# A change to a kernel

A Trainium2 kernel in Tile. Each change is traced through the code before it is run; then its result is given, and at the end why.

## The inputs

From the reference program:

~~~python
D_MODEL = 1024
BATCH = 1
SEQ = 512
DEPTH = 1
N_HEADS_A = 8
HEAD_DIM = 64
WIDTH_A = N_HEADS_A * HEAD_DIM
KV_RANK = 128
IDX_HEADS = 8
IDX_DIM = 64
TOPK_MAX = 256
N_HEADS_B = 8
WIDTH_B = N_HEADS_B * HEAD_DIM
BLOCK_Q = 128
N_BUCKETS = 32
MAX_EXACT = N_BUCKETS // 2
MAX_DISTANCE = 128
ATTN_SCALE = HEAD_DIM ** -0.5
IDX_SCALE = (IDX_HEADS ** -0.5) * (IDX_DIM ** -0.5)
N_GROUPS = 4
EXPERTS_PER_GROUP = 8
N_EXPERTS = N_GROUPS * EXPERTS_PER_GROUP
D_EXPERT = 256
TOP_K_INNER = 2
PLE_DIM = 256
EPS = 1e-6
_COLS = [
    ("q_a", WIDTH_A),
    ("c_kv", KV_RANK),
    ("q_idx", IDX_HEADS * IDX_DIM),
    ("k_idx", IDX_DIM),
    ("w_idx", IDX_HEADS),
    ("qkv_b", 3 * WIDTH_B),
    ("gate_a", D_MODEL),
    ("gate_b", D_MODEL),
]
IN_COLS = sum(c for _, c in _COLS)
kernel_name = "hybrid_dsa_stickbreak_hmoe_block"
_drawn_inputs = setup_inputs
def setup_inputs(seed: int = 0) -> dict:
    key = jax.random.key(seed)
    ks = jax.random.split(key, 24)
    f32 = jnp.float32
    def nrm(k, shape, fan_in):
        return jax.random.normal(k, shape, f32) * (fan_in ** -0.5)
    def gain(k, shape):
        return 1.0 + 0.05 * jax.random.normal(k, shape, f32)
    return {
        "x": jax.random.normal(ks[0], (BATCH, SEQ, D_MODEL), f32),
        "p": jax.random.normal(ks[1], (DEPTH, BATCH, SEQ, PLE_DIM), f32),
        "attn_norm": gain(ks[2], (DEPTH, D_MODEL)),
        "w_in": nrm(ks[3], (DEPTH, D_MODEL, IN_COLS), D_MODEL),
        "kv_norm": gain(ks[4], (DEPTH, KV_RANK)),
        "w_uk": nrm(ks[5], (DEPTH, N_HEADS_A, KV_RANK, HEAD_DIM), KV_RANK),
        "w_uv": nrm(ks[6], (DEPTH, N_HEADS_A, KV_RANK, HEAD_DIM), KV_RANK),
        "rel_bias": 0.5 * jax.random.normal(ks[7], (N_BUCKETS, N_HEADS_A), f32),
        "w_branch_a": nrm(ks[8], (DEPTH, WIDTH_A, D_MODEL), WIDTH_A),
        "w_branch_b": nrm(ks[9], (DEPTH, WIDTH_B, D_MODEL), WIDTH_B),
        "w_out": nrm(ks[10], (DEPTH, D_MODEL, D_MODEL), D_MODEL),
        "ffn_norm": gain(ks[11], (DEPTH, D_MODEL)),
        "w_r1": nrm(ks[12], (DEPTH, D_MODEL, N_GROUPS), D_MODEL),
        "b_r1": 0.01 * jax.random.normal(ks[13], (DEPTH, N_GROUPS), f32),
        "w_r2": nrm(ks[14], (DEPTH, N_GROUPS, D_MODEL, EXPERTS_PER_GROUP), D_MODEL),
        "b_r2": 0.01 * jax.random.normal(ks[15], (DEPTH, N_GROUPS, EXPERTS_PER_GROUP), f32),
        "w_gate": nrm(ks[16], (DEPTH, N_EXPERTS, D_MODEL, D_EXPERT), D_MODEL),
        "w_up": nrm(ks[17], (DEPTH, N_EXPERTS, D_MODEL, D_EXPERT), D_MODEL),
        "w_down": nrm(ks[18], (DEPTH, N_EXPERTS, D_EXPERT, D_MODEL), D_EXPERT),
        "ple_norm": gain(ks[19], (DEPTH, D_MODEL)),
        "w_ple_gate": nrm(ks[20], (DEPTH, D_MODEL, D_MODEL), D_MODEL),
        "w_ple": nrm(ks[21], (DEPTH, PLE_DIM, D_MODEL), PLE_DIM),
        "final_norm": gain(ks[22], (D_MODEL,)),
    }
def setup_inputs(seed=0):
    import zlib
    import numpy as np
    out = dict(_drawn_inputs(seed))
    spreads = {}
    factors = {'kv_norm': 3.131, 'b_r1': 8.0, 'b_r2': 6.96, 'ple_norm': 18.36}
    for name, (base, spread) in spreads.items():
        noise = np.random.default_rng([zlib.crc32(name.encode()), seed]).standard_normal(out[name].shape)
        drawn = base * np.exp(spread * noise) if base else spread * noise
        out[name] = jnp.asarray(drawn.astype(out[name].dtype))
    for name, factor in factors.items():
        out[name] = (out[name] * factor).astype(out[name].dtype)
    return out
~~~

## The kernel

This version passes the check below. Parts that the changes do not touch are left out, as marked.

~~~python
import math
from contextlib import ExitStack
import numpy as np
import concourse.bass as bass
import concourse.tile as tile
from concourse import mybir
from concourse._compat import with_exitstack
F32 = mybir.dt.float32
F32R = mybir.dt.float32r
I32 = mybir.dt.int32
AF = mybir.ActivationFunctionType
ALU = mybir.AluOpType
AX = mybir.AxisListType
PSUM = bass.MemoryType.PSUM
DRAM = bass.MemoryType.DRAM
P = 128
S = 512
D = 1024
NT = S // P
KD = D // P
H = 8
HD = 64
EPS = 1e-6
NEG = -1.0e30
MASKED = -3.0e38
TAKEN = -3.4e38
N_SEL = 128
C_QA, C_CKV, C_QI, C_KI, C_WI = 0, 512, 640, 1152, 1216
C_QB, C_KB, C_VB, C_GA = 1224, 1736, 2248, 2760
def host_consts():
    c = np.zeros((P, 1280), np.float32)
    i = np.arange(P)
    c[:, 0:128] = np.eye(P)
    c[:, 128:256] = -(i[:, None] >= i[None, :]).astype(np.float32)
    c[:, 256:384] = (i[:, None] < i[None, :]).astype(np.float32)
    c[:, 384:896] = np.arange(512)[None, :]
    d = np.maximum(255 - np.arange(384), 0)
    big = 16 + np.floor(np.log(np.maximum(d, 1) / 16.0) / math.log(8.0) * 16 + 1e-9).astype(np.int64)
    bucket = np.where(d < 16, d, np.minimum(big, 31))
    c[:32, 896:1280] = (np.arange(32)[:, None] == bucket[None, :])
    return c
@with_exitstack
def hybrid_layer_kernel(ctx: ExitStack, tc: tile.TileContext, x, p, attn_norm, w_in, kv_norm, w_uk, w_uv,
# ... lines 44 to 46 left out
    cp = ctx.enter_context(tc.tile_pool(name="const", bufs=1))
    ps = ctx.enter_context(tc.tile_pool(name="ps", bufs=1, space=PSUM))
    dr = ctx.enter_context(tc.tile_pool(name="dr", bufs=1, space=DRAM))
    turn = {"pj": 0, "at": 0, "aa": 0}
    def bank(i, name):
        return ps.tile([P, S], F32, tag=f"bank{i}", bufs=1, name=name)
    def rotate(key, first, n, name):
        turn[key] += 1
        return bank(first + turn[key] % n, name)
    def pj(name):
        return rotate("pj", 0, 2, name)
    def at(name):
        return rotate("at", 2, 5, name)
    def aa(name):
        return rotate("aa", 5, 2, name)
    def ov(name):
        return bank(7, name)
    def mm3(o, lhs, rhs, first=True, last=True):
        nc.tensor.matmul(o, lhs[0], rhs[0], start=first, stop=False)
        nc.tensor.matmul(o, lhs[0], rhs[1], start=False, stop=False)
        nc.tensor.matmul(o, lhs[1], rhs[0], start=False, stop=last)
    V = nc.vector
    def pin(made):
        traced = list(nc.cur_bb.bb.instructions)
        at_ = next(i for i in reversed(range(len(traced))) if traced[i] is made.ins)
        prev = next((i for i in reversed(traced[:at_]) if i.engine == made.ins.engine
                     and not isinstance(i, mybir.InstRegisterMove)), None)
        if prev is not None:
            tc.add_manual_dep(made.ins, prev.name,
                              mybir.DependencyInfo(mybir.DependencyClass.NoSync, mybir.DependencyReason.DATA))
        return made
    nc.scalar.preload_act_table_set("natural_log_exp_and_others")
    xin = tc.alloc_tile_pool(name="xin", bufs=4, side="right")
    xs = []
    for t in range(NT):
        xt = xin.tile([P, D], F32, name="xt")
        nc.sync.dma_start(xt, x[0, t * P:(t + 1) * P, :])
        xs.append(xt)
    cst_sb = cp.tile([P, 640], F32, name="cst_sb")
    nc.scalar.dma_start(cst_sb[:, 0:128], cst[:, 0:128])
    norms = cp.tile([32, P], F32, name="norms")
# ... lines 88 to 95 left out
    relb = cp.tile([32, H], F32, name="relb")
    negones = cp.tile([P, P], F32R, name="negones")
    V.memset(negones.bitcast(F32), -1.0)
    mhalf = cp.tile([P, 1], F32, name="mhalf")
    V.memset(mhalf, -0.5)
    gains = cp.tile([P, 32], F32, name="gains")
    negtri, strict_r, ones_r = [cp.tile([P, P], F32R, name=n) for n in ("negtri", "strict_r", "ones_r")]
    V.memset(ones_r.bitcast(F32), 1.0)
    def rstd_of(ss, dst, n, hold=lambda made: made):
        hold(V.tensor_scalar(dst, ss, 1.0 / n, EPS, op0=ALU.mult, op1=ALU.add))
        hold(nc.gpsimd.tensor_tensor(dst, dst, mhalf.to_broadcast([P, dst.shape[1]]), op=ALU.pow))
    def split(hi, lo, raw, on="act", gain=None, hold=lambda made: made):
        if on == "pool":
            hold(nc.gpsimd.tensor_scalar(hi, raw, 1.0 if gain is None else gain, 1.0, op0=ALU.mult, op1=ALU.mult))
        else:
            hold(nc.scalar.activation(hi, raw, AF.Copy, scale=1.0 if gain is None else gain))
        if gain is None:
            hold(V.tensor_sub(lo, raw, hi.bitcast(F32)))
        else:
            hold(V.scalar_tensor_tensor(lo, raw, gain, hi.bitcast(F32), op0=ALU.mult, op1=ALU.subtract))
    res = tc.alloc_tile_pool(name="res", bufs=1, reuse_waits="tile")
    prj = tc.alloc_tile_pool(name="prj", bufs=1, reuse_waits="tile")
    wpool = tc.alloc_tile_pool(name="wpool", bufs=1, reuse_waits="tile")
    AHEAD = 1
    def w_in_cols(c0, n=P, k0=0, nk=KD):
        return [(0, nk * n, dict(k=nk), w_in[0, k0 * P:(k0 + nk) * P, c0:c0 + n].rearrange("(k p) c -> p k c", p=P))]
# ... lines 122 to 124 left out
    FILLS = ([("kb", 0), ("qb", 0)] + [("v", i) for i in range(4)] + [("kb", 1), ("qb", 1), ("ckv", 0),
# ... lines 126 to 139 left out
        for b, src in ((1, w_branch_b), (0, w_branch_a)):
            plan["br", b, c] = [(0, 1024, dict(k=4), src[0, :, c * 256:(c + 1) * 256].rearrange("(k p) c -> p k c", p=P))]
    for nh in range(2):
# ... lines 143 to 149 left out
    def w_load():
        key = w_keys[w_pos[0]]
        w_pos[0] += 1
        raw = wpool.tile([P, 1024], F32, tag="wraw", bufs=3, name="wraw")
        for lo_, hi_, kw, src in plan[key]:
            nc.sync.dma_start(raw[:, lo_:hi_].rearrange("p (k c) -> p k c", **kw), src)
        w_raw[key] = raw
    def w_split():
# ... lines 158 to 161 left out
        raw = w_raw.pop(key)
        n = plan[key][-1][1]
        if key[0] == "wo" and key[1] == 1:
            both = res.tile([P, 2, 1024], F32R, tag="o", bufs=4, name="wo1")
            hi, lo = both[:, 0, :], both[:, 1, :]
        else:
            hi = wpool.tile([P, 1024], F32R, tag="whi", bufs=2, name="whi")
            lo = wpool.tile([P, 1024], F32R, tag="wlo", bufs=2, name="wlo")
        split(hi[:, :n], lo[:, :n], raw[:, :n], on="pool", **(dict(hold=pin) if w_pos[1] <= 2 else {}))
        w_ready[key] = (hi[:, :n], lo[:, :n])
    def take(key, k=KD, ahead=AHEAD):
        want = w_keys.index(key)
        while w_pos[1] <= min(want + ahead, len(w_keys) - 1):
            w_split()
        return [a.rearrange("p (k c) -> p k c", k=k) for a in w_ready.pop(key)]
    os_ = [[res.tile([P, 4, S], F32R, tag="o", bufs=4, name=f"o{b}_{c}") for c in ("hi", "lo")] for b in "ab"]
    hT = [prj.tile([P, KD, S], F32R, tag="hT", bufs=2, name="hT_" + c) for c in ("hi", "lo")]
    gate_d = dr.tile([16, P, S], F32, name="gate_d")
# ... lines 180 to 182 left out
    ss = cp.tile([P, 4], F32, name="ss1")
    for t in range(NT):
        xt = xs[t]
        junk = xin.tile([P, D], F32, tag="junk", name="junk", bufs=1)
# ... lines 187 to 196 left out
    def turn_x(t, k):
        nc.tensor.transpose(tps[k][:, t * P:(t + 1) * P], xs[t][:, k * P:(k + 1) * P], ident)
# ... lines 199 to 202 left out
    def split_x(k):
        turn_x(NT - 1, k)
        split(hT[0][:, k, :], hT[1][:, k, :], tps[k], gain=gains[:, k:k + 1], hold=pin)
    def key_index(k):
        mm3(kp[:72], [w[:, k, :] for w in wki], [a[:, k, :] for a in hT], first=k == 0, last=k == KD - 1)
# ... lines 208 to 220 left out
    def proj_fm(key, dst, t0=0):
        w = take(key)
        for k in range(KD):
            mm3(dst[:, t0:], (w[0][:, k, :], w[1][:, k, :]), (hT[0][:, k, t0:], hT[1][:, k, t0:]),
                first=k == 0, last=k == KD - 1)
    att = tc.alloc_tile_pool(name="att", bufs=1)
    TMP, TMH = 18, 6
    def tmp(name, dt=F32):
        return att.tile([P, S], dt, tag="tmp", bufs=TMP, name=name)
    def tmpw(m, name, dt=F32):
        if m <= 256:
            return att.tile([P, 256], dt, tag="tmh", bufs=TMH, name=name)
        return tmp(name, dt)
    def stack_q(src, r0, t0=0):
        q = att.tile([P, S], F32R, tag="qs", bufs=4, name="qs")
        o0 = 64 - r0
        nc.scalar.activation(q[r0:r0 + 64, t0:], src[r0:r0 + 64, t0:], AF.Copy)
        V.tensor_sub(q[o0:o0 + 64, t0:], src[r0:r0 + 64, t0:], q[r0:r0 + 64, t0:].bitcast(F32))
        return q
    def stack_k(src, r0):
        k = att.tile([P, 2, S], F32R, tag="ks", bufs=3, name="ks")
        o0 = 64 - r0
        nc.scalar.activation(k[r0:r0 + 64, 0], src[r0:r0 + 64], AF.Copy)
        nc.scalar.activation(k[o0:o0 + 64, 0], src[r0:r0 + 64], AF.Copy)
        V.tensor_sub(k[r0:r0 + 64, 1], src[r0:r0 + 64], k[r0:r0 + 64, 0].bitcast(F32))
        V.tensor_sub(k[o0:o0 + 64, 1], src[r0:r0 + 64], k[r0:r0 + 64, 0].bitcast(F32))
        return k
# ... lines 248 to 256 left out
    widx = att.tile([P, NT, H], F32, name="widx")
    work = {qb: att.tile([P, (qb + 1) * P], F32, name=f"work{qb}") for qb in range(4)}
    def idx_proj(c):
        qp = pj("qidx_ps")
        proj_fm(("qi", c), qp, P)
        return [stack_q(qp, 64 * hh, P) for hh in range(2)]
# ... lines 263 to 278 left out
    def f_t5():
        relw = tmpw(P, "relw")[:32, :P]
        V.tensor_copy(relw.rearrange("b (r h) -> b r h", h=H), relb[:, None, :].to_broadcast([32, P // H, H]))
        rv = pj("rv_ps")
        nc.tensor.matmul(rv[:, :384], relw, onehot[:32, :384], start=True, stop=True)
        rvs = tmp("rvs")
        V.tensor_copy(rvs[:, :384], rv[:, :384])
        rv_d = late["rv_d"] = dr.tile([P * H, 384], F32, name="rv_d")
        nc.sync.dma_start(rv_d.rearrange("(i q) m -> q i m", q=P), rvs[:, None, :384].to_broadcast([P, H, 384]))
    def f_t5_load():
        rv_d = late["rv_d"]
        t5 = late["t5"] = att.tile([P, H, 256], F32, name="t5")
        nc.sync.dma_start(t5, bass.AP(tensor=rv_d.tensor, offset=rv_d.offset + 127,
                                      ap=[[H * 384 - 1, P], [384, H], [1, 256]]))
    def index_weights():
        wp = pj("widx_ps")
        for t in range(NT):
            nc.tensor.transpose(wp[:, t * H:(t + 1) * H], widxT[64:72, t * P:(t + 1) * P], ident[64:72, 64:72])
        V.tensor_scalar(widx.rearrange("p t h -> p (t h)"), wp[:, :NT * H], (H ** -0.5) * (HD ** -0.5), None, op0=ALU.mult)
# ... lines 298 to 307 left out
    def topk_rounds():
        for qb in range(1, 4):
# ... lines 310 to 313 left out
            for i in range(N_SEL // 8):
                top8 = att.tile([P, 8], F32, tag="top8", name="top8", bufs=2)
# ... lines 316 to 321 left out
    def run_rounds(n):
        for _ in range(n):
            next(rounds, None)
    heads = {}
    def fill(f):
        kind, i = f
        if kind in ("kb", "qb", "qa"):
# ... lines 329 to 331 left out
            t = att.tile([P, S], F32, tag=tag, bufs=3 if kind == "kb" else 4, name=tag)
            nc.scalar.activation(t, pp, AF.Copy, scale=sc)
            heads[f] = t
        elif kind == "v":
            c, kh = i // 2, i % 2
            if i == 0:
                late["vb"] = att.tile([P, NT, S], F32, tag="v", bufs=2, name="vb")
# ... lines 339 to 360 left out
        elif kind == "uv":
            uhi, ulo = take(f, 2)
            uk = late["uk"] = att.tile([P, 2, S], F32R, name="uk")
            V.tensor_copy(uk[:, 0], uhi[:, 0])
            V.tensor_copy(uk[:, 1], ulo[:, 0])
            va = late["va"] = att.tile([P, NT, S], F32, tag="v", bufs=2, name="va")
# ... lines 367 to 376 left out
    def ckv_norm():
        sps = pj("css_ps")
        for t in range(NT):
            nc.tensor.matmul(sps[:, t:t + 1], late["sq"][:, t * P:(t + 1) * P], ones_r.bitcast(F32)[:, 0:1], start=True, stop=True)
        rc = late["rc"] = att.tile([P, NT], F32, name="rc")
        rstd_of(sps[:, :NT], rc, P)
    def ckv_scale():
        rbp = pj("rb_ps")
        for t in range(NT):
            nc.tensor.transpose(rbp[:, t * P:(t + 1) * P], late["rc"][:, t:t + 1].to_broadcast([P, P]), ident)
        cT = late["cT"]
        V.tensor_mul(cT, cT, rbp)
        late["cs"] = [tmp("cs", F32R) for _ in range(2)]
        split(late["cs"][0], late["cs"][1], cT)
    def evac_o(b, pr, o_ps):
        split(os_[b][0][:, pr, :], os_[b][1][:, pr, :], o_ps)
    BANK = {0: (0, 0), 1: (1, 0), 2: (2, 0), 3: (1, 384)}
    WID = {0: 512, 1: 512, 2: 256}
    ORDER = ((1, (1, 3)), (2, (2,)), (0, (0,)))
    hb = {}
    def strict_causal(t, b):
        if b == 1:
            ap = t.rearrange("p (a c) -> p a c", c=P)[:, 0:4:3, :]
            pat = [[0, 2], [1, P]]
        else:
            ap, pat = t[:, :P], [[1, P]]
        nc.gpsimd.affine_select(ap, ap, pattern=pat, compare_op=ALU.is_gt, fill=0.0, base=0, channel_multiplier=-1)
    def b_stack(h):
        hb[h] = {"qk": (stack_q(heads["qb", h // 2], 64 * (h % 2)), stack_k(heads["kb", h // 2], 64 * (h % 2)))}
# ... lines 406 to 420 left out
        for b, _ in ORDER:
            nc.scalar.activation(ts[b], ts[b], AF.Exp, scale=-1.0)
        for b, _ in ORDER:
# ... lines 424 to 426 left out
        for b, _ in ORDER:
# ... lines 428 to 449 left out
    def b_out(pr):
        o_ps = pj("ob_ps")
        for j in range(4):
            b, c0 = BANK[j]
            for hh in range(2):
                h = 2 * pr + hh
                nc.tensor.matmul(o_ps[64 * hh:64 * hh + 64, j * P:], late["vb"][:, j, h * HD:(h + 1) * HD],
                                 hb[h]["av"][b][:, c0:c0 + (4 - j) * P], start=j == 0, stop=j == 3)
        evac_o(1, pr, o_ps)
    ua = {}
    sa = {}
    def a_stack(pr):
        ka = pj("ka_ps")
        uk = late["uk"]
        mm3(ka, [uk[:, i, pr * P:(pr + 1) * P] for i in range(2)], late["cs"])
        sa[pr] = ([stack_q(heads["qa", pr], 64 * hh) for hh in range(2)], [stack_k(ka, 64 * hh) for hh in range(2)])
# ... lines 466 to 478 left out
    def a_logits(u):
# ... lines 480 to 482 left out
        for hh in range(2):
# ... lines 484 to 489 left out
            st = att.tile([P, 4], F32, tag="st", bufs=4, name="st")
# ... lines 491 to 525 left out
    NF = len(FILLS)
    ZF = [3, 6, 10, 14, 18, 22, 25, 29]
    SF, UA = [z + 3 for z in ZF], [17 + u for u in range(16)]
    at_fill = {}
    def when(i, fn, *a):
        at_fill.setdefault(i, []).append((fn, a))
# ... lines 532 to 551 left out
    for i in range(max(at_fill) + 1):
# ... lines 553 to 560 left out
        if i == 0:
            idx_score(3, idx_last)
        run_rounds(48 if i + 2 >= UA[0] else (3, 3, 3, 3, 4)[i % 5])
    att.release()
    br = tc.alloc_tile_pool(name="br", bufs=1, reuse_waits="tile")
    xp = tc.alloc_tile_pool(name="xp", bufs=1, side="right", reuse_waits="tile")
    x2 = xp.tile([P, NT, D], F32, name="x2")
    mwa = tc.alloc_tile_pool(name="mwa", bufs=1, side="right", reuse_waits="tile")
    NA, NC, NB = 2, 2, 3
    G, E = 4, 8
    NE, NPR = G * E, G * E // 2
    slots = {"a": (mwa, NA, "mw"), "p": (mwa, 1, "pw"), "e": (mwa, 1, "pe")}
    wq = {}
    NU = 3 * NPR
    loaded = [0]
    only_b = []
    def slot(which, dt, name):
        pool, n, tag = slots[which]
        return pool.tile([P, 2, 2048], dt, tag=tag, bufs=n, name=name)
    def next_slot(n):
        if only_b:
            return "cb"[n % (NC + NB) >= NC]
        return "acb"[sum(n % (NA + NC + NB) >= m for m in (NA, NA + NC))]
    queue = []
    DEPTH = 3
    def queue_load(dma):
        if len(queue) >= DEPTH:
            tc.add_manual_dep(dma.ins, queue[-DEPTH].ins.name,
                              mybir.DependencyInfo(mybir.DependencyClass.Sync, mybir.DependencyReason.DATA))
        queue.append(dma)
    def load_experts(upto, after=()):
        while loaded[0] < min(upto, NU):
            n = loaded[0]
            i, u = n // 3, n % 3
            w_ = wq[i, u] = slot(next_slot(n), F32, "ew")
            for j in range(2):
                if u < 2:
                    src = (w_gate, w_up)[j][0, 2 * i:2 * i + 2].rearrange("e (p k) f -> p e (k f)", k=KD)
                    load = nc.sync.dma_start(w_[:, j, :].rearrange("p (e c) -> p e c", e=2), src[:, :, u * D:(u + 1) * D])
                else:
                    load = nc.sync.dma_start(w_[:, j, :], w_down[0, 2 * i + j].rearrange("(p k) f -> p (k f)", k=2))
                queue_load(load)
                for a in after:
                    tc.add_manual_dep(load.ins, a.ins.name,
                                      mybir.DependencyInfo(mybir.DependencyClass.Sync, mybir.DependencyReason.DATA))
            loaded[0] += 1
    ple = {}
    def ple_load():
        both = slot("p", F32, "wpe")
        ple["w"] = both[:, 0, :].rearrange("p (k d) -> p k d", k=2)
        queue_load(nc.sync.dma_start(ple["w"], w_ple[0].rearrange("(k p) d -> p k d", p=P)))
        ple["p"] = both[:, 1, :D].rearrange("p (t c) -> p t c", t=NT)
        ple["pT"] = both[:, 1, D:].rearrange("p (k t) -> p k t", k=2)
        queue_load(nc.sync.dma_start(ple["p"], p[0, 0].rearrange("(t p) c -> p t c", p=P)))
        ple["pe"] = slot("e", F32, "pe").rearrange("p a (b d) -> p (a b) d", b=2)
    def ple_turn():
        for k in range(2):
            tp = at("pT_ps2")
            for t in range(NT):
                nc.tensor.transpose(tp[:, t * P:(t + 1) * P], ple["p"][:, t, k * P:(k + 1) * P], ident)
            nc.scalar.activation(ple["pT"][:, k, :], tp, AF.Copy)
    def ple_part(t, nh):
        pp = at("pe_ps")
        for k in range(2):
            nc.tensor.matmul(pp, ple["pT"][:, k, t * P:(t + 1) * P], ple["w"][:, k, nh * S:(nh + 1) * S],
                             start=k == 0, stop=k == 1)
        nc.scalar.activation(ple["pe"][:, t, nh * S:(nh + 1) * S], pp, AF.Copy)
    mh, ml = [prj.tile([P, KD, S], F32R, tag="hT", bufs=2, name=n) for n in ("mh", "ml")]
    sgs = {}
    def load_gates(m):
        for b in range(2):
            sgs[b, m] = br.tile([P, S], F32, tag="sg", bufs=6, name="sg")
            nc.sync.dma_start(sgs[b, m], gate_d[8 * b + m])
# ... lines 634 to 656 left out
    gpm = cp.tile([P, KD], F32, name="gpm")
    nc.scalar.dma_start(gpm, ffn_norm[0].rearrange("(p k) -> p k", k=KD))
    wr = xp.tile([P, KD, 36], F32, name="wr")
# ... lines 660 to 662 left out
    rb = cp.tile([P, 36], F32, name="rb")
    nc.scalar.dma_start(rb[:, 0:4], b_r1.to_broadcast([P, 4]))
    nc.scalar.dma_start(rb[:, 4:36], b_r2[0].rearrange("g e -> (g e)")[None, :].to_broadcast([P, 32]))
    h2_d = dr.tile([S, D], F32, name="h2_d")
    ssh = cp.tile([P, 2, NT], F32, name="ssh")
    h2t = {}
    def add_x2(acc, t, nh):
        xd = x2[:, t, nh * S:(nh + 1) * S]
        V.tensor_add(xd, acc, xd)
        nc.scalar.activation(acc, xd, AF.Square, accum_out=ssh[:, nh, t:t + 1])
    def norm_h2(t):
        s2 = ssh[:, 1, t:t + 1]
        V.tensor_add(s2, ssh[:, 0, t:t + 1], s2)
        rstd_of(s2, s2, D)
        h2 = xp.tile([P, D], F32, tag="xg", bufs=2, name="h2")
        V.tensor_scalar(h2, x2[:, t, :], s2, None, op0=ALU.mult)
        nc.sync.dma_start(h2_d[t * P:(t + 1) * P, :], h2)
    def turn_x2(t, nh):
        x2T = xp.tile([P, 4, P], F32, tag="xT", bufs=4, name="x2T")
        tp = at("x2T_ps")
        for k in range(4):
            nc.tensor.transpose(tp[:, k * P:(k + 1) * P], x2[:, t, (4 * nh + k) * P:(4 * nh + k + 1) * P], ident)
        flat = x2T.rearrange("p k t -> p (k t)")
        nc.scalar.activation(flat[:, :256], tp[:, :256], AF.Copy)
        V.tensor_copy(flat[:, 256:], tp[:, 256:])
        h2t[t, nh] = x2T
    def logits(t, nh):
        for k in range(4):
            nc.tensor.matmul(lgp[:, t * 36:(t + 1) * 36], h2t[t, nh][:, k, :], wr[:, 4 * nh + k, :],
                             start=t == 0 and nh == 0 and k == 0, stop=t == NT - 1 and nh == 1 and k == 3,
                             skip_group_check=True)
        if nh:
            V.scalar_tensor_tensor(lg[:, t, :], lgp[:, t * 36:(t + 1) * 36], ssh[:, 1, t:t + 1], rb, op0=ALU.mult,
                                   op1=ALU.add)
# ... lines 697 to 713 left out
    mwc = tc.alloc_tile_pool(name="mwc", bufs=1, side="right", reuse_waits="tile")
# ... lines 715 to 717 left out
    lg = cp.tile([P, NT, 36], F32, name="lg")
# ... lines 719 to 740 left out
    mo = tc.alloc_tile_pool(name="mo", bufs=1, reuse_waits="tile")
    mwb = tc.alloc_tile_pool(name="mwb", bufs=1, reuse_waits="tile")
# ... lines 743 to 745 left out
    def sm(*shape):
        small[0] += 1
        return mo.tile([P, *shape], F32, name=f"sm{small[0]}")
    gl = lg[:, :, 0:G]
    el = lg[:, :, G:].rearrange("p t (g e) -> p t g e", g=G)
    iom = {n: cp.tile([P, n], F32, name=f"iom{n}") for n in (G, E)}
    for n in (G, E):
        pin(V.tensor_scalar(iom[n], iota_f[:, :n], float(-n), None, op0=ALU.add))
    tok = cp.tile([P, 2, NT], F32, name="tok")
    nc.gpsimd.iota(tok, pattern=[[0, 2], [P, NT]], base=1, channel_multiplier=1, allow_small_or_imprecise_dtypes=True)
    def bc(a, n):
        return a[:, :, None].to_broadcast([P, a.shape[1], n])
    def first_max(src, n, oh):
        mx, ix = sm(NT), sm(NT)
        V.tensor_reduce(mx, src, axis=AX.X, op=ALU.max)
        V.tensor_tensor(oh, src, bc(mx, n), op=ALU.is_equal)
        io = iom[n][:, None, :].to_broadcast([P, NT, n])
        V.tensor_tensor(oh, oh, io, op=ALU.mult)
        V.tensor_reduce(ix, oh, axis=AX.X, op=ALU.min)
        V.tensor_tensor(oh, io, bc(ix, n), op=ALU.is_equal)
        return mx
# ... lines 767 to 770 left out
    V.tensor_tensor(es4, el, gohb, op=ALU.mult)
# ... lines 772 to 776 left out
    CAP = 64
# ... lines 778 to 781 left out
    hits = mo.tile([P, NT, NE], F32R, name="hits")
# ... lines 783 to 793 left out
    V.tensor_reduce(oh16, ev, axis=AX.X, op=ALU.add)
# ... lines 795 to 799 left out
    V.scalar_tensor_tensor(pos, par, float(CAP), r, op0=ALU.mult, op1=ALU.add)
    V.tensor_scalar(ov_, r, float(CAP), None, op0=ALU.is_ge)
    V.scalar_tensor_tensor(pos, ov_, 1000.0, pos, op0=ALU.mult, op1=ALU.add)
    ge, gs_, pg = sm(NT, G), sm(NT), sm(NT)
    V.tensor_tensor(ge, gl, bc(gmx, G), op=ALU.subtract)
    nc.scalar.activation(ge, ge, AF.Exp)
    V.tensor_reduce(gs_, ge, axis=AX.X, op=ALU.add)
# ... lines 807 to 815 left out
    vtok = mo.tile([P, 2 * NT, NPR], F32R, name="vtok")
# ... lines 817 to 821 left out
    for j in range(2 * NT):
        if j % 4 == 0:
            hot4 = mo.tile([P, 4, P], F32R, tag="y", bufs=4, name="hot4")
# ... lines 825 to 831 left out
    trow = mo.tile([P, NPR], I32, name="trow")
# ... lines 833 to 836 left out
    for i in range(2):
        g_ = xp.tile([P, D], F32, tag="xg", bufs=2, name=f"xg{i}")
# ... lines 839 to 845 left out
    cnti = mo.tile([P, 1], I32, name="cnti")
# ... lines 847 to 853 left out
    def pair_in(i):
        g_ = xg[i % 2]
        st_[i] = {}
        st_[i]["in"] = nc.gpsimd.indirect_dma_start(out=g_, out_offset=None, in_=h2_d,
                                     in_offset=bass.IndirectOffsetOnAxis(ap=trow[:, i:i + 1], axis=0),
                                     bounds_check=S - 1, oob_is_err=False)
        gk = g_.rearrange("s (p k) -> s k p", k=KD)
        xT = []
        for half in range(2):
            xT.append(xp.tile([P, 4, P], F32, tag="xT", bufs=4, name="xT"))
            tp = at("xg_ps")
            for k in range(4):
                nc.tensor.transpose(tp[:, k * P:(k + 1) * P], gk[:, 4 * half + k, :], ident)
            for k in range(4):
                kk = 4 * half + k
                nc.scalar.activation(xT[half][:, k, :], tp[:, k * P:(k + 1) * P], AF.Copy, scale=gpm[:, kk:kk + 1])
        hT_ = mo.tile([P, S], F32R, tag="hotT", bufs=2, name="hotT")
        V.tensor_scalar(hT_, iota_t, tokf[:, i:i + 1], None, op0=ALU.is_equal)
        st_[i].update(xT=xT, hot=hT_, y={})
    def pair_gu(i):
        xT = st_[i]["xT"]
        gu_ps = pj("gu_ps")
        for k in range(KD):
            for e in range(2):
                nc.tensor.matmul(gu_ps[64 * e:64 * e + 64, :], xT[k // 4][:, k % 4, 64 * e:64 * e + 64],
                                 wq[i, k // 4][:, :, e * D + (k % 4) * 256:e * D + (k % 4 + 1) * 256], start=k == 0, stop=k == KD - 1)
        hid = mo.tile([P, 256], F32, tag="hid", bufs=2, name="hid")
        nc.scalar.activation(hid, gu_ps[:, :256], AF.Silu)
        V.tensor_mul(hid, hid, gu_ps[:, 256:])
        st_[i]["hid"] = hid
    def pair_hid(i):
        hk = st_[i]["hid"].rearrange("s (p k) -> s k p", k=2)
        tp = pj("hid_ps")
        for k in range(2):
            nc.tensor.transpose(tp[:, k * P:(k + 1) * P], hk[:, k, :], ident)
        hidT = mo.tile([P, 2, P], F32, tag="hidT", bufs=2, name="hidT")
        V.tensor_copy(hidT.rearrange("p k t -> p (k t)"), tp[:, :256])
        st_[i]["hidT"] = hidT
    def pair_down(i):
        hidT = st_[i]["hidT"]
        w = tab[:, 1, i:i + 1]
        for nh in range(2):
            yp = at("yp")
            for k in range(2):
                for e in range(2):
                    nc.tensor.matmul(yp[64 * e:64 * e + 64, :], hidT[:, k, 64 * e:64 * e + 64],
                                     wq[i, 2][:, e, k * D + nh * S:k * D + (nh + 1) * S], start=k == 0, stop=k == 1)
            y = [mo.tile([P, S], F32R, tag="y", bufs=4, name="y" + c) for c in "hl"]
            split(y[0], y[1], yp, gain=w)
            st_[i]["y"][nh] = y
    def pair_out(i, nh, ts=range(NT)):
        yh, yl = st_[i]["y"][nh]
        hT_ = st_[i]["hot"]
        for t in ts:
            cp_ = at("cmb_ps")
            nc.tensor.matmul(cp_, hT_[:, t * P:(t + 1) * P], yh, start=True, stop=False)
            nc.tensor.matmul(cp_, hT_[:, t * P:(t + 1) * P], yl, start=False, stop=True)
            xd = x2[:, t, nh * S:(nh + 1) * S]
            V.tensor_add(xd, cp_, xd)
    def overflow():
        most = nc.values_load(cnti[0:1, 0:1], min_val=0, max_val=2 * S)
        with tc.If(most > CAP):
            comb = sm(NT, NE)
            V.tensor_tensor(comb, Es[:, 0], bc(over[:, 0], NE), op=ALU.mult)
            rest = t1[:, 0].rearrange("p (t e) -> p t e", e=NE)
            V.tensor_tensor(rest, Es[:, 1], bc(over[:, 1], NE), op=ALU.mult)
            V.tensor_add(comb, comb, rest)
            hT2 = slot("a", F32, "hT2").rearrange("p a (k t) -> p (a k) t", t=S)
            hr = slot("a", F32, "hr")
            wd_ = hr[:, 0, :].rearrange("p (k d) -> p k d", k=2)
            fh = hr[:, 1, D:].rearrange("p (f s) -> p f s", f=2)
            for t in range(NT):
                hr_ = hr[:, 1, :D]
                nc.sync.dma_start(hr_, h2_d[t * P:(t + 1) * P, :])
                hrk = hr_.rearrange("s (p k) -> s k p", k=KD)
                for k in range(KD):
                    tp = at("of_ps")
                    nc.tensor.transpose(tp[:, :P], hrk[:, k, :], ident)
                    V.tensor_scalar(hT2[:, k, t * P:(t + 1) * P], tp[:, :P], gpm[:, k:k + 1], None,
                                    op0=ALU.mult)
            fw2 = slot("p", F32, "fw")
            fw = [fw2[:, b, :].rearrange("p (k f) -> p k f", k=KD) for b in range(2)]
            with tc.For_i(0, NE, 1) as ei:
                for w_, src in zip(fw, (w_gate, w_up)):
                    nc.sync.dma_start(w_, src[0, bass.ds(ei, 1)].rearrange("o (p k) f -> p (o k) f", k=KD))
                nc.sync.dma_start(wd_, w_down[0, bass.ds(ei, 1)].rearrange("o (k p) f -> p (o k) f", p=P))
                for f in range(2):
                    pp = [pj("ofg"), pj("ofu")]
                    for b in range(2):
                        for k in range(KD):
                            nc.tensor.matmul(pp[b], fw[b][:, k, f * P:(f + 1) * P], hT2[:, k, :],
                                             start=k == 0, stop=k == KD - 1)
                    nc.scalar.activation(fh[:, f, :], pp[0], AF.Silu)
                    V.tensor_mul(fh[:, f, :], fh[:, f, :], pp[1])
                for t in range(NT):
                    for nh in range(2):
                        yp = ov("ofy")
                        for k in range(2):
                            nc.tensor.matmul(yp, fh[:, k, t * P:(t + 1) * P], wd_[:, k, nh * S:(nh + 1) * S],
                                             start=k == 0, stop=k == 1)
                        xd = x2[:, t, nh * S:(nh + 1) * S]
                        V.scalar_tensor_tensor(xd, yp, comb[:, t, 0:1], xd, op0=ALU.mult, op1=ALU.add)
                V.tensor_copy(rest[:, :, :NE - 1], comb[:, :, 1:])
                V.tensor_copy(comb[:, :, :NE - 1], rest[:, :, :NE - 1])
    wpg = {}
    graw = {}
    def load_wpg(nh):
        graw[nh] = slot("a" if nh else "p", F32, "wgraw").rearrange("p a (k c) -> p (a k) c", c=S)
        for j in range(2):
            queue_load(nc.sync.dma_start(graw[nh][:, 4 * j:4 * j + 4, :],
                                         w_ple_gate[0, 4 * j * P:4 * (j + 1) * P, nh * S:(nh + 1) * S]
                                         .rearrange("(k p) c -> p k c", p=P)))
    def split_wpg(nh, j, where):
        unit = slot(where, F32R, "wpg")
        for k in range(4 * j, 4 * j + 4):
            hi, lo = [unit[:, i, (k % 4) * S:(k % 4 + 1) * S] for i in range(2)]
            raw, g = graw[nh][:, k, :], gains[:, 8 + k:9 + k]
            if nh == 0:
                nc.scalar.activation(hi, raw, AF.Copy, scale=g)
                pin(V.scalar_tensor_tensor(lo, raw, g, hi.bitcast(F32), op0=ALU.mult, op1=ALU.subtract))
            else:
                nc.gpsimd.tensor_scalar(raw, raw, g, 1.0, op0=ALU.mult, op1=ALU.mult)
                nc.scalar.activation(hi, raw, AF.Copy)
                nc.gpsimd.tensor_tensor(lo, raw, hi.bitcast(F32), op=ALU.subtract)
            wpg[k, nh] = (hi, lo)
    ss3 = sm(5, NT)
    h3t = {}
    def turn_h3(t):
        xt = x2[:, t, :]
        if t % 2 == 0:
            ple["h3T"] = slot("c", F32R, "h3T")
        hs = h3t[t] = ple["h3T"][:, t % 2, :].rearrange("p (a k t) -> p a k t", a=2, k=KD)
        for half in range(2):
            tp = at("h3_ps")
            for k in range(4):
                kk = 4 * half + k
                nc.tensor.transpose(tp[:, k * P:(k + 1) * P], xt[:, kk * P:(kk + 1) * P], ident)
            hi, lo = [hs[:, i, 4 * half:4 * half + 4, :].rearrange("p k t -> p (k t)") for i in range(2)]
            nc.scalar.activation(hi, tp, AF.Copy)
            pin(V.tensor_sub(lo, tp, hi.bitcast(F32)))
        s3 = ss3[:, 0, t:t + 1]
        junk = xp.tile([P, D], F32, tag="xg", bufs=2, name="junk3")
        nc.scalar.activation(junk, xt, AF.Square, accum_out=s3)
        rstd_of(s3, s3, D)
    ready = []
    def finish():
        t = ready.pop(0)
        cuts = (slice(0, S), slice(S, S + 256), slice(S + 256, D)) if t == NT - 1 else (slice(0, S), slice(S, D))
        xt, s3 = x2[:, t, :], ss3[:, 1, t:t + 1]
        for n, c in enumerate(cuts):
            if n == 2:
                pin(V.scalar_tensor_tensor(xt[:, c], xt[:, c], s3, fin[:, c], op0=ALU.mult, op1=ALU.mult))
            elif n:
                pin(V.tensor_scalar(xt[:, c], xt[:, c], s3, None, op0=ALU.mult))
            else:
                nc.scalar.activation(xt[:, c], xt[:, c], AF.Copy, scale=s3)
            nc.sync.dma_start(out[0, t * P:(t + 1) * P, c], xt[:, c])
    def gate_x3(t, nh):
        xt = x2[:, t, :]
        s3 = ss3[:, 1, t:t + 1]
        last_ = t == NT - 1 and nh
        for n, w in ((0, 256), (256, 256)) if last_ else ((0, S),):
            c = slice(nh * S + n, nh * S + n + w)
            gp = pj("pg_ps")[:, :w]
            for k in range(KD):
                mm3(gp, [h3t[t][:, i, k, :] for i in range(2)], [a[:, n:n + w] for a in wpg[k, nh]], first=k == 0,
                    last=k == KD - 1)
            y = xp.tile([P, S], F32, tag="xT", bufs=4, name="sg3")[:, :w]
            nc.scalar.activation(y, gp, AF.Sigmoid, scale=ss3[:, 0, t:t + 1])
            pin(V.tensor_mul(y, y, ple["pe"][:, t, c]))
            pin(V.tensor_add(xt[:, c], xt[:, c], y))
            part = ss3[:, 2, t:t + 1] if nh or n else s3
            if n:
                pin(V.tensor_tensor_reduce(out=y, in0=xt[:, c], in1=xt[:, c], scale=1.0, scalar=0.0, op0=ALU.mult,
                                           op1=ALU.add, accum_out=part))
            else:
                nc.scalar.activation(y, xt[:, c], AF.Square, accum_out=part)
                nc.gpsimd.tensor_tensor(xt[:, c], xt[:, c], fin[:, c], op=ALU.mult)
            if ready:
                finish()
            if nh == 0 or last_ and n == 0:
                V.tensor_scalar(s3, s3 if nh == 0 else part, 1.0 / D, EPS if nh == 0 else s3, op0=ALU.mult, op1=ALU.add)
        if nh:
            pin(V.tensor_scalar(s3, part, 1.0 / D, s3, op0=ALU.mult, op1=ALU.add))
            nc.gpsimd.tensor_tensor(s3, s3, mhalf, op=ALU.pow)
            ready.append(t)
    LATE = NPR - 8
    pair_in(0)
    load_experts(NA + NC + NB, [st_[0]["in"]])
    for i in range(NPR):
        if i == LATE:
            only_b.append(1)
        if i == 11:
            overflow()
        load_experts(3 * i + NA + NC + NB + 3)
        if i == 13:
            load_wpg(0)
        if i == NPR - 1:
            load_wpg(1)
        pair_gu(i)
        if i + 1 < NPR:
            pair_in(i + 1)
        if i:
            pair_out(i - 1, 0)
        pair_hid(i)
        if i:
            pair_out(i - 1, 1)
        pair_down(i)
    fin = xp.tile([P, D], F32, tag="xg", bufs=2, name="fin")
    queue_load(nc.sync.dma_start(fin, final_norm[None, :].to_broadcast([P, D])))
    last = NPR - 1
    split_wpg(0, 0, "b")
    pair_out(last, 0, (0, 1))
    pair_out(last, 1, (0, 1))
    split_wpg(0, 1, "b")
    turn_h3(0)
    pair_out(last, 0, (2,))
    pair_out(last, 1, (2,))
    turn_h3(1)
    pair_out(last, 0, (3,))
    pair_out(last, 1, (3,))
    split_wpg(1, 0, "b")
    split_wpg(1, 1, "a")
    for nh in range(2):
        for t in range(NT):
            gate_x3(t, nh)
# ... lines 1080 to 1082 left out
    mwb.release()
    mo.release()
    mwc.release()
    mwa.release()
    xp.release()
_INS = ["x", "p", "attn_norm", "w_in", "kv_norm", "w_uk", "w_uv", "rel_bias", "w_branch_a", "w_branch_b", "w_out",
        "ffn_norm", "w_r1", "b_r1", "w_r2", "b_r2", "w_gate", "w_up", "w_down", "ple_norm", "w_ple_gate", "w_ple",
        "final_norm"]
_OUTS = [((1, 512, 1024), "float32")]
def kernel(**inputs):
    import numpy as _np
    import concourse.bacc as _bacc
    import concourse.tile as _tile
    from concourse import mybir as _mybir
    from concourse.bass_utils import run_bass_kernel_spmd as _run
    nc = _bacc.Bacc("TRN2", target_bir_lowering=False, num_devices=1)
    arrays, args = {}, []
    for name in _INS + ["consts"]:
        a = host_consts() if name == "consts" else _np.ascontiguousarray(inputs[name])
        arrays[f"in_{name}_dram"] = a
        args.append(nc.dram_tensor(f"in_{name}_dram", a.shape, _mybir.dt.from_np(a.dtype), kind="ExternalInput").ap())
    for i, (shape, dtype) in enumerate(_OUTS):
        dt = _mybir.dt.from_np(_np.dtype(dtype))
        args.append(nc.dram_tensor(f"out_{i}_dram", shape, dt, kind="ExternalOutput").ap())
    with _tile.TileContext(nc) as tc:
        hybrid_layer_kernel(tc, *args)
    r = _run(nc, [arrays], core_ids=[0])
    got = tuple(r.results[0][f"out_{i}_dram"] for i in range(len(_OUTS)))
    return got[0]
~~~

## The check

Each version is built for the chip and then run in the instruction-level simulator with its race detector on. The run must end, and the outputs must be finite and agree with the reference within bounds. A version can fail by a data race, a semaphore race, a deadlock, NaN or inf, wrong values, a read of memory that it has not written, or a refusal by the build. The simulator fills memory that was never written with NaN and refuses most reads of bytes that still belong to an earlier tile. Tile gives a tile its slot at its first write; tiles of one tag take their slots in the order in which the code first writes them, while other ready work may be reordered; a deadlock over slots is found when the kernel is built.

## Change 1, to the kernel above

~~~diff
--- before.py
+++ after.py
@@ -573,13 +573,10 @@
     wq = {}
     NU = 3 * NPR
     loaded = [0]
-    only_b = []
     def slot(which, dt, name):
         pool, n, tag = slots[which]
         return pool.tile([P, 2, 2048], dt, tag=tag, bufs=n, name=name)
     def next_slot(n):
-        if only_b:
-            return "cb"[n % (NC + NB) >= NC]
         return "acb"[sum(n % (NA + NC + NB) >= m for m in (NA, NA + NC))]
     queue = []
     DEPTH = 3
@@ -918,47 +915,45 @@
             rest = t1[:, 0].rearrange("p (t e) -> p t e", e=NE)
             V.tensor_tensor(rest, Es[:, 1], bc(over[:, 1], NE), op=ALU.mult)
             V.tensor_add(comb, comb, rest)
-            hT2 = slot("a", F32, "hT2").rearrange("p a (k t) -> p (a k) t", t=S)
-            hr = slot("a", F32, "hr")
-            wd_ = hr[:, 0, :].rearrange("p (k d) -> p k d", k=2)
-            fh = hr[:, 1, D:].rearrange("p (f s) -> p f s", f=2)
+            work_ = slot("c", F32, "of").rearrange("p a (b c) -> p (a b) c", c=D)
+            hT2, fw = work_[:, 0, :].rearrange("p (k t) -> p k t", k=KD), work_[:, 1:3, :]
+            wd_ = work_[:, 3, :]
+            fws = [fw[:, b, :].rearrange("p (k f) -> p k f", k=KD) for b in range(2)]
             for t in range(NT):
-                hr_ = hr[:, 1, :D]
+                hr_ = fw[:, 0, :]
                 nc.sync.dma_start(hr_, h2_d[t * P:(t + 1) * P, :])
                 hrk = hr_.rearrange("s (p k) -> s k p", k=KD)
                 for k in range(KD):
                     tp = at("of_ps")
                     nc.tensor.transpose(tp[:, :P], hrk[:, k, :], ident)
-                    V.tensor_scalar(hT2[:, k, t * P:(t + 1) * P], tp[:, :P], gpm[:, k:k + 1], None,
-                                    op0=ALU.mult)
-            fw2 = slot("p", F32, "fw")
-            fw = [fw2[:, b, :].rearrange("p (k f) -> p k f", k=KD) for b in range(2)]
-            with tc.For_i(0, NE, 1) as ei:
-                for w_, src in zip(fw, (w_gate, w_up)):
-                    nc.sync.dma_start(w_, src[0, bass.ds(ei, 1)].rearrange("o (p k) f -> p (o k) f", k=KD))
-                nc.sync.dma_start(wd_, w_down[0, bass.ds(ei, 1)].rearrange("o (k p) f -> p (o k) f", p=P))
-                for f in range(2):
-                    pp = [pj("ofg"), pj("ofu")]
-                    for b in range(2):
-                        for k in range(KD):
-                            nc.tensor.matmul(pp[b], fw[b][:, k, f * P:(f + 1) * P], hT2[:, k, :],
-                                             start=k == 0, stop=k == KD - 1)
-                    nc.scalar.activation(fh[:, f, :], pp[0], AF.Silu)
-                    V.tensor_mul(fh[:, f, :], fh[:, f, :], pp[1])
-                for t in range(NT):
+                    V.tensor_scalar(hT2[:, k, :], tp[:, :P], gpm[:, k:k + 1], None, op0=ALU.mult)
+                with tc.For_i(0, NE, 1) as ei:
+                    yps = [at("ofy") for _ in range(2)]
+                    for f in range(2):
+                        for w_, src in zip(fws, (w_gate, w_up)):
+                            nc.sync.dma_start(w_, src[0, bass.ds(ei, 1)].rearrange("o (p k) f -> p (o k) f", k=KD)
+                                              [:, :, f * P:(f + 1) * P])
+                        nc.sync.dma_start(wd_, w_down[0, bass.ds(ei, 1)].rearrange("o (k p) d -> p (o k) d", p=P)[:, f, :])
+                        pp = [pj("ofg"), pj("ofu")]
+                        for b in range(2):
+                            for k in range(KD):
+                                nc.tensor.matmul(pp[b][:, :P], fws[b][:, k, :], hT2[:, k, :],
+                                                 start=k == 0, stop=k == KD - 1)
+                        fh = mo.tile([P, 256], F32, tag="hid", bufs=2, name="fh")[:, :P]
+                        nc.scalar.activation(fh, pp[0][:, :P], AF.Silu)
+                        V.tensor_mul(fh, fh, pp[1][:, :P])
+                        for nh in range(2):
+                            nc.tensor.matmul(yps[nh], fh, wd_[:, nh * S:(nh + 1) * S], start=f == 0, stop=f == 1)
                     for nh in range(2):
-                        yp = ov("ofy")
-                        for k in range(2):
-                            nc.tensor.matmul(yp, fh[:, k, t * P:(t + 1) * P], wd_[:, k, nh * S:(nh + 1) * S],
-                                             start=k == 0, stop=k == 1)
                         xd = x2[:, t, nh * S:(nh + 1) * S]
-                        V.scalar_tensor_tensor(xd, yp, comb[:, t, 0:1], xd, op0=ALU.mult, op1=ALU.add)
-                V.tensor_copy(rest[:, :, :NE - 1], comb[:, :, 1:])
-                V.tensor_copy(comb[:, :, :NE - 1], rest[:, :, :NE - 1])
+                        V.scalar_tensor_tensor(xd, yps[nh], comb[:, t, 0:1], xd, op0=ALU.mult, op1=ALU.add)
+                    V.tensor_copy(rest[:, :, :NE - 1], comb[:, :, 1:])
+                    V.tensor_copy(rest[:, :, NE - 1:], comb[:, :, :1])
+                    V.tensor_copy(comb, rest)
     wpg = {}
     graw = {}
     def load_wpg(nh):
-        graw[nh] = slot("a" if nh else "p", F32, "wgraw").rearrange("p a (k c) -> p (a k) c", c=S)
+        graw[nh] = slot("pa"[nh], F32, "wgraw").rearrange("p a (k c) -> p (a k) c", c=S)
         for j in range(2):
             queue_load(nc.sync.dma_start(graw[nh][:, 4 * j:4 * j + 4, :],
                                          w_ple_gate[0, 4 * j * P:4 * (j + 1) * P, nh * S:(nh + 1) * S]
@@ -968,13 +963,9 @@
         for k in range(4 * j, 4 * j + 4):
             hi, lo = [unit[:, i, (k % 4) * S:(k % 4 + 1) * S] for i in range(2)]
             raw, g = graw[nh][:, k, :], gains[:, 8 + k:9 + k]
-            if nh == 0:
-                nc.scalar.activation(hi, raw, AF.Copy, scale=g)
-                pin(V.scalar_tensor_tensor(lo, raw, g, hi.bitcast(F32), op0=ALU.mult, op1=ALU.subtract))
-            else:
-                nc.gpsimd.tensor_scalar(raw, raw, g, 1.0, op0=ALU.mult, op1=ALU.mult)
-                nc.scalar.activation(hi, raw, AF.Copy)
-                nc.gpsimd.tensor_tensor(lo, raw, hi.bitcast(F32), op=ALU.subtract)
+            nc.gpsimd.tensor_scalar(raw, raw, g, 1.0, op0=ALU.mult, op1=ALU.mult)
+            nc.scalar.activation(hi, raw, AF.Copy)
+            nc.gpsimd.tensor_tensor(lo, raw, hi.bitcast(F32), op=ALU.subtract)
             wpg[k, nh] = (hi, lo)
     ss3 = sm(5, NT)
     h3t = {}
@@ -1037,43 +1028,45 @@
             pin(V.tensor_scalar(s3, part, 1.0 / D, s3, op0=ALU.mult, op1=ALU.add))
             nc.gpsimd.tensor_tensor(s3, s3, mhalf, op=ALU.pow)
             ready.append(t)
-    LATE = NPR - 8
+    last = NPR - 1
     pair_in(0)
     load_experts(NA + NC + NB, [st_[0]["in"]])
     for i in range(NPR):
-        if i == LATE:
-            only_b.append(1)
-        if i == 11:
-            overflow()
+        if i == last - 3:
+            load_wpg(0)
         load_experts(3 * i + NA + NC + NB + 3)
-        if i == 13:
-            load_wpg(0)
-        if i == NPR - 1:
+        if i == last:
             load_wpg(1)
         pair_gu(i)
         if i + 1 < NPR:
             pair_in(i + 1)
+        if i == last - 1:
+            split_wpg(0, 0, "b")
+        if i == last:
+            split_wpg(0, 1, "a")
         if i:
             pair_out(i - 1, 0)
+        if i == last:
+            overflow()
         pair_hid(i)
         if i:
-            pair_out(i - 1, 1)
+            pair_out(i - 1, 1, range(NT if i < last else 2))
         pair_down(i)
     fin = xp.tile([P, D], F32, tag="xg", bufs=2, name="fin")
     queue_load(nc.sync.dma_start(fin, final_norm[None, :].to_broadcast([P, D])))
-    last = NPR - 1
-    split_wpg(0, 0, "b")
-    pair_out(last, 0, (0, 1))
+    pair_out(last - 1, 1, (2,))
+    pair_out(last, 0, (0,))
+    pair_out(last - 1, 1, (3,))
+    pair_out(last, 0, (1,))
     pair_out(last, 1, (0, 1))
-    split_wpg(0, 1, "b")
     turn_h3(0)
     pair_out(last, 0, (2,))
     pair_out(last, 1, (2,))
+    pair_out(last, 0, (3,))
     turn_h3(1)
-    pair_out(last, 0, (3,))
     pair_out(last, 1, (3,))
     split_wpg(1, 0, "b")
-    split_wpg(1, 1, "a")
+    split_wpg(1, 1, "p")
     for nh in range(2):
         for t in range(NT):
             gate_x3(t, nh)
~~~

### Trace

1. Hunks in order.
- `only_b` goes: `next_slot(n)` is always the 7-cycle, n%7 in 0,1 → a (tag mw, 2 slots), 2,3 → c, 4,5,6 → b.
- `overflow`: one `slot("c")` tile cut into four [P,1024] parts (hT2, gate, up, wd_); `For_i` inside the t loop; `yps` from `at`, `fh` from tag hid; `comb` rotated cyclically.
- `load_wpg`: `"pa"[nh]`.
- `split_wpg`: both halves scale `raw` in place on GpSimd.
- Main loop: `load_wpg(0)` at i=12, `split_wpg(0,0,"b")` at i=14, `split_wpg(0,1,"a")` and `overflow()` at i=15, shortened `pair_out(14,1)`.
- Tail: `pair_out` reordered, `split_wpg(1,1,"p")`.

2. Slot assignment. The definitions of `slots["c"]` and `slots["b"]` are left out; the printed constants are NC=2, NB=3. Unit n = 3i+u. Units 28-34: a a c c b b b; 35-41: a a c c b b b; 42-47: a a c c b b. Pair 14 is 42(a), 43(a), 44(c); pair 15 is 45(c), 46(b), 47(b). `load_experts(3*i+10)` reaches 46 at i=12 and 48 at i=13, so unit 47 is traced in trip 13.

3. Tag a. Write order: 35, 36, 42, 43, graw[1], wpg(0,1). Unit 42 takes the slot of 35 (pair 11, u=2, freed by `pair_down(11)`), 43 that of 36 (freed by `pair_gu(12)`). Both are last read in `pair_gu(14)`, so graw[1] and wpg(0,1) each find a slot in trip 15. Nothing further is asked of a. No shortage.

4. Tag p, one slot. graw[0] at i=12 follows "wpe", whose readers sit in `ple_turn` and `ple_part`; their call sites are left out. graw[0] is last read by `split_wpg(0,1,"a")` in trip 15, which frees the slot for `split_wpg(1,1,"p")`, whose source graw[1] lies in a. `"pa"[nh]` equals the old expression. Closed.

5. Tag b, three slots. Write order: 39, 40, 41, 46, 47, wpg(0,0), wpg(1,0). 46 takes 39's slot (`pair_gu(13)`), 47 takes 40's (`pair_gu(13)`), wpg(0,0) takes 41's (`pair_down(13)`), all before trip 14's split. wpg(1,0) takes 46's after `pair_gu(15)`. Do the loads block the sync queue in a cycle? Each load waits on TensorE work of pairs whose units are earlier on that queue, so the chain runs forward.

6. Tag c, two slots. Write order: 37, 38, 44, 45, "of", h3T, h3T. 44 takes 37's slot, 45 takes 38's. At `overflow()` in trip 15, 44 was last read by `pair_down(14)` and 45 by `pair_gu(15)`, both traced earlier. "of" gets a slot. The first h3T takes the other, the second takes the one of "of" after the block. Fits.

7. Small tags across the `If` block, which is scheduled as one unit. At `overflow()`, `pair_gu(15)` and `pair_out(14,0)` are traced; `pair_hid(15)` is not.
- hid, `bufs=2`: hid(14) was consumed by `pair_hid(14)`; hid(15) is live across the block. One slot is left. Two `fh` tiles are traced in each loop body, f=0 and f=1. Can one slot serve both? `fh` of f=0 is last read by the two `matmul(yps[nh], fh, ...)` of f=0, which need nothing from f=1, so the slot is released in time.
- y(14) nh=1 and hotT 14, 15 are live across the block, and the block allocates neither tag.

8. PSUM in the block. `at` gives bank 2 + turn%5; two consecutive calls give two different banks, so `yps[0]` and `yps[1]` each own a bank, with `start=f == 0`, `stop=f == 1`. The Trainium skill, PSUM — Partial Sum Buffer, warns that a second first-matmul in the same bank and quadrant clears the bits of an open group; the starts of `pp` fall in banks 0 and 1, and no `at` call comes between f=0 and f=1. `gu_ps` of pair 15 is consumed by the Silu and `tensor_mul` in `pair_gu(15)`, and every `cmb_ps` by its `tensor_add`, so no bank is held across the block.

9. Values in the block. `work_` is [P,4,1024]. hT2 is [P,8,128] for one token tile; feature index p*8+k in `hrk`, in `gpm` and in the weight view `(p k)`. `fws[b]` is [P,8,128], columns f*128 onward. `pp[b][:, :P]` is [hidden, token]; as lhsT, `fh` contracts against `wd_`, rows f*128+p of `w_down` through `(k p)` and `[:, f, :]`. `hr_` aliases `fws[0]` but all eight transposes of trip t read it before the loop's load overwrites it, inside one tile whose accesses Tile tracks. The DMA sources end in contiguous runs of 128 and 1024 elements. `comb` rotates left by one each trip: trip 0 uses expert 0, trip 31 expert 31, and after 32 rotations the original order is back for t+1. `rest` is fully written, columns 0-30 and 31, before `tensor_copy(comb, rest)`. The loops are sequential, not nested dynamically. Whether four register-indexed loops fit the register budget, the Trainium skill does not say; each loop closes before the next opens.

10. Does the block run? It needs `most > 64`; the mean load is 1024/32 = 32 per expert with router biases near 0.08. Either way step 9 holds. The adds into `x2` commute with the pending `pair_out` adds, and `turn_h3` comes later.

11. `split_wpg`. Operands `raw`, `g`, `hi`, `lo` are all SBUF, legal for GpSimd. Each k slice of `raw` is scaled once: j=0 covers k 0-3, j=1 covers 4-7. Two Pool ops on the same partitions have the ScalarE copy between them as a data dependency. At i=14 these follow the gather of `pair_in(15)` on the Pool queue, so no gather stands behind them. The removed `pin` carried order only, no data.

12. Tail coverage. `pair_out(14,1)`: t 0,1 in the loop, 2 and 3 after. `pair_out(15,0)`: 0,1,2,3. `pair_out(15,1)`: 0,1,2,3. `turn_h3(0)` and `turn_h3(1)` follow every add to their tiles; the later `turn_h3` calls are in lines left out, after all adds.

13. Tag y, four slots. `pair_down(15)` writes nh=0 into the slots of y(14) nh=0, already consumed. Its nh=1 split needs the slots of y(14) nh=1, whose last readers, `pair_out(14,1,(2,))` and `(3,)`, are now traced after it. A cycle? Let the two `yp` be at-turns A and A+1, A+1 held until the split. The tail's `cmb_ps` take A+2 (14,1,t2), A+3 (15,0,t0), A+4 (14,1,t3), A+5 (15,0,t1), A+6 (15,1,t0). A+6 is the first to reuse the bank of A+1, and it needs y(15) nh=1 anyway. A+2 and A+4 need only TensorE, free banks and VectorE adds. The waiting split has no slot, and other ready work may pass it; `split` here has no `pin`. The first pinned VectorE op after it is in `turn_h3(0)`, behind all of these. The release at A+4 is reachable, so the cycle does not close.

14. Weighing. Slot counts for a, b, c, p and hid balance, banks stay apart, and the arithmetic matches. The riskiest new access is the write of y(15) nh=1 into slots still read by `pair_out(last - 1, 1, (3,))`; that call lands on turn A+4, before the held bank returns at A+6. The version is expected to build, finish and agree with the reference; a slot deadlock at build is the main residual risk.

Verdict before the run: it passes the check (chance of passing: 66 in 100).

### Result

The version deadlocked.

~~~text
DeadlockException: Deadlock detected!
Tile fh_6109 (needed by I-6043, BassTileConditionalBlock from kernel.py::912) is waiting for a slot of tag 'hid' of pool 'mo' (bufs=2); only 1 of that tag's slots is held (by hid_5997), but this control-flow block can't start until as many are free as its body uses.
If the tiles on a line above must be live at the same time, raise bufs= for their tag or give some of them another tag.
  line 1100, in kernel: with _tile.TileContext(nc) as tc:
~~~

## Trying a fix

The message says that the conditional block cannot start: `fh_6109` asks for tag `hid`, `bufs=2`, while `hid_5997` holds one slot, and as many slots must be free as the body uses. The body makes an `fh` for `f=0` and another for `f=1` in each of its four loops, and the tag has two slots, so it asks for two. In trip 15 the order is `pair_gu(15)`, which writes `hid`, then `overflow()`, then `pair_hid(15)`, whose transposes are the last readers. The holder therefore waits behind the block that waits for it. The line that set it off is `overflow()` placed before `pair_hid(i)`. A repair must leave both slots free at entry. Moving the call behind `pair_hid(i)` does so without another buffer, and keeps the late block and both `fh` tiles. Of the block's other tags, `c` and the banks show no such holder.

~~~diff
--- before.py
+++ after.py
@@ -1047,7 +1047,7 @@
         if i:
             pair_out(i - 1, 0)
+        pair_hid(i)
         if i == last:
             overflow()
-        pair_hid(i)
         if i:
             pair_out(i - 1, 1, range(NT if i < last else 2))
~~~

`hid` of pair 15 is now read out before the block, so both slots of its tag can be free. `hidT` stays live, but the block makes no tile of that tag, and the bank of `hid_ps` is emptied by the copy into `hidT`. Tag `c` still has a slot for `of`. The remaining risk is the y split of pair 15, whose slots wait for `pair_out` calls in the tail, and the nested loops that no run has reached. A pass is more likely than not. Chance of passing: 77 in 100.

The patched version passed the check.

The run confirms that the build finds no deadlock once `pair_hid(15)` is traced before `overflow()`, and that the tail's y order holds; the patched version was not run on a chip. It cures the fault for the check, in one hunk. It gives up `pair_hid(15)` as work behind the block. Whether the block's body was executed is not shown. No other printed place needs the same mend. Leaving both slots of `hid` free is not the only possible repair, as the try had it: the message also names another tag or a larger `bufs=`. The try's count for tag `c` rests on the definition of `slots["c"]`, which is left out; the pass shows only that the build found enough slots.

## Why change 1 failed

The deciding rule comes from the message: a control-flow block starts only when as many slots of a tag are free as its body uses. A slot held by a tile that the block does not use, and whose release must come after the block, cannot be counted. Here `hid_ps` takes bank 0 or 1, and the `pp` tiles of the block take both of these tags earlier in the code, so the transposes of `pair_hid(15)` cannot be moved ahead of the block. It holds whether or not `most > CAP` at run time, because the slots are handed out when the kernel is built. The original kernel called `overflow()` at the top of trip 11, before `pair_gu(11)`, and cut `fh` from `hr`, a `slot("a")` tile, so the block took nothing from hid.

On a chip. The build stops while the instructions are being ordered, so no program exists and nothing reaches a chip.

The trace in hindsight. Step 7 reached the place and counted correctly: "hid(15) is live across the block. One slot is left." It then asked "Can one slot serve both?" and closed with "so the slot is released in time". That assumed the block may start with one slot free and pass it from tile to tile inside. Reuse inside the body is not the fault, since the eight `fh` tiles of the patched version still share the two slots of hid; what counts is the number free at entry. The step had itself noted that the block "is scheduled as one unit", and did not test its one free slot against that. Step 14 then listed hid among the tags whose slot counts balance. The slot orders in steps 3, 5 and 6 and the bank turns in step 13 recount correctly. The y ordering that step 14 ranked riskiest is unchanged in the patched version, which passed, so step 13's finding that the cycle does not close holds.

To carry over. When a tile allocation is added inside a `tc.If` block or the block is moved, count for each tag the slots its body uses and compare with `bufs` minus the tiles of that tag that the block does not use, that are written before the block and whose last reads cannot be ordered before it. A last read that the code places after the block is one to check. Here, that one slot could have served the body's tiles in turn did not let the block start with only one free.
